# A change to a kernel

A Trainium2 kernel in raw Bass. Each change is traced through the code before it is run; then its result is given, and at the end why.

## The inputs

From the reference program:

~~~python
D_MODEL = 2048
BATCH = 1
SEQ = 256
DEPTH = 2
D_MIX = D_MODEL
ATTN_HEAD_DIM = 64
ATTN_Q_HEADS = (D_MIX // 2) // ATTN_HEAD_DIM
ATTN_KV_HEADS = ATTN_Q_HEADS // 8
ATTN_Q_WIDTH = ATTN_Q_HEADS * ATTN_HEAD_DIM
ATTN_KV_WIDTH = ATTN_KV_HEADS * ATTN_HEAD_DIM
WINDOW = 128
ATTN_BLOCK = WINDOW
ROPE_THETA = 10000.0
HGRN_HEAD_DIM = 128
HGRN_HEADS = (D_MIX // 4) // HGRN_HEAD_DIM
HGRN_WIDTH = HGRN_HEADS * HGRN_HEAD_DIM
MLSTM_HEAD_DIM = 128
MLSTM_HEADS = (D_MIX // 4) // MLSTM_HEAD_DIM
MLSTM_WIDTH = MLSTM_HEADS * MLSTM_HEAD_DIM
MLSTM_CONV = 4
CHUNK = 64
IN_SIZES = (ATTN_Q_WIDTH, ATTN_KV_WIDTH, ATTN_KV_WIDTH,
            HGRN_WIDTH, HGRN_WIDTH, HGRN_WIDTH, HGRN_WIDTH,
            2 * MLSTM_WIDTH, MLSTM_WIDTH, MLSTM_WIDTH, MLSTM_HEADS, MLSTM_HEADS)
IN_DIM = sum(IN_SIZES)
MIX_OUT = ATTN_Q_WIDTH + HGRN_WIDTH + MLSTM_WIDTH
PEER_HEADS = 8
PEER_NKEYS = 128
PEER_EXPERTS = PEER_NKEYS * PEER_NKEYS
PEER_TOPK = 16
PEER_KEY_DIM = 256
TINY = 1e-30
def setup_inputs(seed: int = 0) -> dict:
    key = jax.random.key(seed)
    ks = jax.random.split(key, 17)
    def nrm(k, shape, scale):
        return jax.random.normal(k, shape, jnp.float32) * scale
    return {
        'x': nrm(ks[0], (BATCH, SEQ, D_MODEL), 1.0),
        'norm_mix': 1.0 + nrm(ks[1], (DEPTH, D_MODEL), 0.02),
        'w_in': nrm(ks[2], (DEPTH, D_MODEL, IN_DIM), D_MODEL ** -0.5),
        'w_out': nrm(ks[3], (DEPTH, MIX_OUT, D_MODEL), MIX_OUT ** -0.5),
        'attn_sinks': nrm(ks[4], (DEPTH, ATTN_Q_HEADS), 0.5),
        'hgrn_lb_logits': nrm(ks[5], (DEPTH, HGRN_WIDTH), 0.5),
        'hgrn_out_norm': 1.0 + nrm(ks[6], (DEPTH, HGRN_WIDTH), 0.02),
        'mlstm_conv': nrm(ks[7], (DEPTH, MLSTM_CONV, 2 * MLSTM_WIDTH), MLSTM_CONV ** -0.5),
        'mlstm_i_bias': nrm(ks[8], (DEPTH, MLSTM_HEADS), 0.1),
        'mlstm_f_bias': jnp.linspace(3.0, 6.0, MLSTM_HEADS, dtype=jnp.float32)[None, :]
                        + nrm(ks[9], (DEPTH, MLSTM_HEADS), 0.1),
        'norm_ffn': 1.0 + nrm(ks[10], (DEPTH, D_MODEL), 0.02),
        'peer_query': nrm(ks[11], (DEPTH, D_MODEL, PEER_HEADS * PEER_KEY_DIM), D_MODEL ** -0.5),
        'peer_sub_keys': nrm(ks[12], (DEPTH, 2, PEER_HEADS, PEER_NKEYS, PEER_KEY_DIM // 2),
                             (PEER_KEY_DIM // 2) ** -0.5),
        'peer_u': nrm(ks[13], (DEPTH, PEER_EXPERTS, D_MODEL), D_MODEL ** -0.5),
        'peer_v': nrm(ks[14], (DEPTH, PEER_EXPERTS, D_MODEL), PEER_TOPK ** -0.5),
        'norm_final': 1.0 + nrm(ks[15], (D_MODEL,), 0.02),
    }
def setup_inputs(seed=0):
    import zlib
    import numpy as np
    out = dict(_drawn_inputs(seed))
    spreads = {}
    factors = {'attn_sinks': 4.618,
     'hgrn_out_norm': 3.004,
     'mlstm_i_bias': 22.761,
     'norm_final': 7.534,
     'norm_ffn': 2.808}
    for name, (base, spread) in spreads.items():
        noise = np.random.default_rng([zlib.crc32(name.encode()), seed]).standard_normal(out[name].shape)
        drawn = base * np.exp(spread * noise) if base else spread * noise
        out[name] = jnp.asarray(drawn.astype(out[name].dtype))
    for name, factor in factors.items():
        out[name] = (out[name] * factor).astype(out[name].dtype)
    return out
~~~

## The kernel

This version passes the check below. Parts that the changes do not touch are left out, as marked.

~~~python
from contextlib import ExitStack
import numpy as np
import concourse.bass as bass
from concourse import mybir
ALU = mybir.AluOpType
ACT = mybir.ActivationFunctionType
F32 = mybir.dt.float32
F32R = mybir.dt.float32r
U32 = mybir.dt.uint32
I32 = mybir.dt.int32
AX_X = mybir.AxisListType.X
P = 128
SEQ, D, DEPTH = 256, 2048, 2
NB = SEQ // P
NC = D // P
# ... lines 16 to 19 left out
HEADS, NKEYS, TOPK = 8, 128, 16
EXPERTS = NKEYS * NKEYS
FLOOR = 2.0 ** -60
COLS = dict(qa=0, ka=1024, va=1152, qh=1280, fh=1792, ih=2304, gh=2816, qkm=3328, vm=4352, om=4864, gates=5376)
# ... lines 24 to 33 left out
QPIECES = HEADS // 2 * QP
# ... lines 35 to 41 left out
RING = 4
VECTOR_ROWS = TOPK // 2
U_ROWS = GROUPS * TOPK + VECTOR_ROWS
V_ROWS = GROUPS * TOPK - VECTOR_ROWS
U_TURNS, V_TURNS = U_ROWS // RING - 1, V_ROWS // RING
# ... lines 47 to 49 left out
for _name, _n in (("ident", P), ("causal", P), ("levels", NL * P), ("window", 2 * P), ("cos", NB * 32),
                  ("sin", NB * 32), ("pick", NH * P), ("iota", TOPK)):
# ... lines 52 to 54 left out
def constants():
# ... lines 56 to 74 left out
    put("iota", np.arange(TOPK)[None, :])
    return c
class Signal:
    def __init__(self, sem, per_layer, start=0):
        self.sem, self.per_layer, self.start = sem, per_layer, start
    def upto(self, layer, n):
        return layer * self.per_layer + (n + self.start)
def trunk(nc, x, norm_mix, w_in, w_out, attn_sinks, hgrn_lb_logits, hgrn_out_norm, mlstm_conv, mlstm_i_bias,
          mlstm_f_bias, norm_ffn, peer_query, peer_sub_keys, peer_u, peer_v, norm_final, consts, out):
    with ExitStack() as ctx:
        def sb(name, shape, dt=F32):
            return ctx.enter_context(nc.sbuf_tensor(name, shape, dt))
        def signal(name, per_layer, start=0):
            return Signal(ctx.enter_context(nc.semaphore(name)), per_layer, start)
# ... lines 89 to 95 left out
        keysT = sb("keysT", [P, 2 * HEADS, NKEYS])
        gain = sb("gain", [P, D])
        work = sb("work", [P, 4 * NC * 256])
        PS = ctx.enter_context(nc.psum_tensor("PS", [P, 8, 512], F32))
        ones = sb("ones", [P, P])
        diag = sb("diag", [P, RING, P])
# ... lines 102 to 114 left out
        rstd = sb("rstd", [P, NB])
# ... lines 116 to 124 left out
        layer_base = sb("layer_base", [P, 1])
        idx_u = [sb(f"idx_u{b}", [P, TOPK], U32) for b in range(NB)]
# ... lines 127 to 130 left out
        tops = sb("tops", [P, TOPK])
        gsum = sb("gsum", [P, 2])
        def const(name):
            a, b = CONST[name]
            return cst[:, a:b]
        ident = const("ident")
# ... lines 137 to 151 left out
        hgain = keysT[:, 0:4, :].rearrange("p a n -> p (a n)").unsqueeze(1)
# ... lines 153 to 167 left out
        urow = [region(i * D, D) for i in range(RING)]
        vrow = [region((RING + i) * D, D) for i in range(RING)]
# ... lines 170 to 173 left out
        first_raw = region(RING * D, QP * D).rearrange("p (c n) -> p c n", c=NC)
# ... lines 175 to 178 left out
        topif = tk[:, 64:96].rearrange("p (s k) -> p s k", s=2)
        sel = tk[:, 96:112].bitcast(U32)
        selhl = tk[:, 112:144].bitcast(U32).rearrange("p (s k) -> p s k", s=2)
        selhlf = tk[:, 144:176].rearrange("p (s k) -> p s k", s=2)
        selidx = tk[:, 176:208].rearrange("p (s k) -> p s k", s=2)
        idxf = tk[:, 208:224]
        texp = tk[:, 224:240]
        left = tk[:, 240:496].rearrange("p (s n) -> p s n", s=2)
        cand = tk[:, 496:752]
        cand2 = tk[:, 752:1008]
        hot = tk[:, 1008:1520].rearrange("p (s k j) -> p s k j", s=2, k=TOPK)
        def u_turn(l, g, k):
            first = g == 0 and k < RING
            return (l * U_TURNS + g * (TOPK // RING) + k // RING + (1 if first else 0)) * 16
# ... lines 193 to 207 left out
        def bank(i, n=1):
# ... lines 209 to 229 left out
        sumsq_ready = signal("sumsq_ready", 3, start=1)
        var_ready = signal("var_ready", 3, start=1)
        std_ready = signal("std_ready", 3, start=1)
# ... lines 233 to 286 left out
        first_turned = signal("first_turned", NB)
        first_taken = signal("first_taken", NB)
        first_keyed = signal("first_keyed", NB)
        keys_turned = signal("keys_turned", 4)
        keys_taken = signal("keys_taken", 4)
        query_done = signal("query_done", QPIECES, start=1)
        query_taken = signal("query_taken", QTAKES)
        keyed = signal("keyed", HEADS - 1, start=1)
# ... lines 295 to 300 stand in the diff
        second_u_loaded = [signal(f"second_u_loaded{i}", 16) for i in range(RING)]
        v_loaded = [signal(f"v_loaded{i}", V_TURNS * 16) for i in range(RING)]
        u_free = signal("u_free", U_ROWS, start=RING)
        v_free = signal("v_free", V_ROWS, start=RING)
        dotted = signal("dotted", GROUPS)
        gelued = signal("gelued", GROUPS)
        act_ready = signal("act_ready", GROUPS)
        diag_ready = signal("diag_ready", V_ROWS)
# ... lines 309 to 318 left out
        def _(sp):
# ... lines 320 to 323 left out
            for l in range(DEPTH):
                def load_piece(p):
# ... lines 326 to 333 left out
                    if j == KV:
                        g = COLS["gates"]
                        sp.dma_start(dst[:, :, m:n], src[:, :, g:g + 2 * NH]).then_inc(raw_loaded[p % RAWS].sem, 16)
                stop_until(sp, "sp", vidx_ready.sem, vidx_ready.upto(l, 0))
                sp.dma_start(gain[:].unsqueeze(1), layer_of(norm_mix, l).partition_broadcast(P)).then_inc(gain_loaded.sem, 16)
# ... lines 339 to 359 left out
                sp.dma_start(ffn_gain.unsqueeze(1), layer_of(norm_ffn, l).partition_broadcast(P)).then_inc(gain_loaded.sem, 16)
# ... lines 361 to 376 left out
            for b, n, part in ((0, 2, slice(0, D)), (1, 4, slice(0, D // 2)), (1, 6, slice(D // 2, D))):
# ... lines 378 to 381 left out
        def _(pe):
            for s in (pieces_used, query_done, keyed):
# ... lines 384 to 391 left out
            def turn_mix(l, f):
                g, b = mix_tile(f)
                if l > 0 and f == 0:
                    pe.wait_ge(top_taken.sem, top_taken.upto(l, 0))
# ... lines 396 to 399 left out
            def products(dst, left, right, first, last):
                for i, (a, b) in enumerate(((0, 0), (0, 1), (1, 0))):
                    mm = pe.matmul(dst, left[a], right[b], start=(first and i == 0), stop=(last and i == 2))
                return mm
            def project(l, p):
# ... lines 405 to 410 left out
                for i in range(QC):
                    c = QC * q + i
                    first, last = c == 0, c == NC - 1
                    if name in ("fh", "qh", "qkm0", "qkm1"):
                        d = dst.rearrange("p b (m t) -> p (b m) t", m=2)
                        for m in range(4):
                            mm = products(d[:, m, :], [x[:, i, m * P:(m + 1) * P] for x in w], [x[:, c, :] for x in h],
                                          first and m % 2 == 0, last and m % 2 == 1)
                    else:
                        for b in range(NB):
                            mm = products(dst[:, b, 0:n], [x[:, c, b * P:(b + 1) * P] for x in h], [x[:, i, :] for x in w], first, last)
                mm.then_inc(pieces_used.sem, 1)
            for l in range(DEPTH):
# ... lines 424 to 428 left out
                def level(i):
                    if i == NL:
                        pe.wait_ge(level_taken.sem, level_taken.upto(l, NL))
                        d = bank(4, 2).rearrange("p (b h t) -> p b h t", h=NH, b=NB)
                        for h in range(NH):
                            for b in range(NB):
                                r = slice(b * P, (b + 1) * P)
# ... lines 436 to 473 left out
                def scores(n):
# ... lines 475 to 482 left out
                    for i in range(nh):
                        h = h0 + i
                        r = slice(DH * (h % 2), DH * (h % 2) + DH)
# ... lines 486 to 631 left out
                            mm = pe.matmul(PS[:, 2 + b, 0:256], ht[x][:, c, b * P:(b + 1) * P], first_w[c // (NC // 2)][y][:, c % (NC // 2), :],
                                           start=(c == 0 and (x, y) == (0, 0)), stop=(c == NC - 1 and (x, y) == (1, 0)))
                    return mm
                def turn_first(b):
                    pe.wait_ge(first_natural.sem, first_natural.upto(l, b + 1))
                    for s in range(2):
                        t = pe.transpose(PS[:, 6, s * SEQ + b * P:s * SEQ + (b + 1) * P],
                                         qp_odd[:, (2 * b + s) * P:(2 * b + s + 1) * P], ident)
# ... lines 640 to 647 stand in the diff
                    mm.then_inc(first_keyed.sem, 1)
                def query_odd(s):
                    pe.wait_ge(wq_lo_ready.sem, wq_lo_ready.upto(l, 3 + s))
                    for i in range(NC // 2):
                        c = NC // 2 * s + i
                        for m in range(2):
                            mm = products(q_out[:, 2 + m, :], [x[:, i, m * P:(m + 1) * P] for x in first_w[s]], [x[:, c, :] for x in ht],
                                          c == 0 and m == 0, c == NC - 1 and m == 1)
                    mm.then_inc(query_done.sem, 1)
                def query(i, q):
# ... lines 658 to 664 left out
                    mm.then_inc(query_done.sem, 1)
                def key_scores(h, r, takes):
                    pe.wait_ge(query_taken.sem, query_taken.upto(l, takes))
                    pe.wait_ge(top_taken.sem, top_taken.upto(l, h * NB))
# ... lines 669 to 674 left out
                def sum_rows(h, b, k, last=False):
# ... lines 676 to 680 left out
                    pe.wait_ge(v_loaded[n % RING].sem, (l * V_TURNS + g * (TOPK // RING) + n // RING) * 16 + 16)
                    for j in range(4):
                        mm = pe.matmul(PS[:, j, :], diag[:, n % RING, :], vrow[n % RING][:, j * 512:(j + 1) * 512],
# ... lines 684 to 703 left out
                first_block(1, range(2, NC // 2), every).then_inc(query_done.sem, 1)
                pe.wait_ge(turned_dve.sem, turned_dve.upto(l, 16 + NB * NO))
                first_block(1, range(NC // 2, NC), every).then_inc(query_done.sem, 1)
# ... lines 707 to 736 left out
        def _(act):
# ... lines 738 to 744 left out
            def round_piece(l, p):
# ... lines 746 to 748 left out
                elif p == 0:
                    act.wait_ge(query_done.sem, query_done.upto(l, 0))
# ... lines 751 to 757 left out
            act.activation(hn[:, 0, :], xs[:, 0, :], ACT.Square, accum_out=ss[:, 0:1]).then_inc(sumsq_ready.sem, 1)
            act.wait_ge(var_ready.sem, 1)
            act.activation(rms[:], ss[:], ACT.Sqrt).then_inc(std_ready.sem, 1)
            round_piece(0, 0)
            take_mix(0, range(8))
            for l in range(DEPTH):
# ... lines 764 to 768 left out
                def drain(j):
                    round_to(4 * j + 6)
                    act.wait_ge(pieces_used.sem, pieces_used.upto(l, 4 * (j + 1)))
                    name = SLABS[j][0]
                    p = pair(j)
                    pt = p.rearrange("p b (m t) -> p (b m) t", m=2)
                    if name == "fh":
                        act.activation(cum, pt, ACT.Sigmoid)
                        a = act.activation(kk, pt, ACT.Sigmoid, scale=-1.0)
                    elif name == "qh":
                        a = act.activation(silq, pt, ACT.Silu)
                    elif name in ("qa0", "qa1"):
                        c = 512 * int(name[2])
                        a = act.activation(qraw[:, :, c:c + 512], p, ACT.Copy)
                    elif name == "kv":
                        act.activation(gnat[:], p[:, :, 256:256 + 2 * NH], ACT.Copy)
                        a = act.activation(kvraw, p[:, :, 0:256], ACT.Copy)
                    elif name in ("qkm0", "qkm1"):
                        m = 4 * int(name[3])
                        a = act.activation(cin[:, m:m + 4, :], pt, ACT.Copy)
                    elif name == "ih":
                        a = act.activation(vh, p, ACT.Copy)
                    elif name == "vm":
                        a = act.activation(vaug[:, :, :, 0:P], p.rearrange("p b (h n) -> p b h n", h=NH), ACT.Copy)
                    elif name == "gh":
                        a = act.activation(gsilu, p, ACT.Silu)
                    else:
                        a = act.activation(om_sig, p, ACT.Sigmoid)
                    a.then_inc(drained.sem, 1)
# ... lines 798 to 890 left out
                def round_first(j):
                    r, s = j // 2, j % 2
                    if r == 0:
                        for q in range(2 * s, 2 * s + 2):
                            act.wait_ge(first_loaded[q].sem, first_loaded[q].upto(l, 16))
                        act.wait_ge(pieces_used.sem, pieces_used.upto(l, PIECES - 2 + s))
                    else:
                        act.wait_ge(query_done.sem, query_done.upto(l, j - 1))
                    act.activation(hi[s][:].rearrange("p (c n) -> p c n", c=NC // 2).bitcast(F32R),
                                   first_raw[:, s * NC // 2:(s + 1) * NC // 2, 256 * r:256 * (r + 1)], ACT.Copy).then_inc(wq_hi_ready.sem, 1)
                def round_query(i, q):
                    act.wait_ge(wq_loaded.sem, wq_loaded.upto(l, 16 * (QP * i + q + 1)))
                    act.wait_ge(query_done.sem, query_done.upto(l, QP * i + QP + q - 1))
# ... lines 904 to 919 left out
                def take_natural(b):
                    act.activation(qp_odd[:, b * SEQ:(b + 1) * SEQ], PS[:, 2 + b, 0:SEQ], ACT.Copy).then_inc(first_natural.sem, 1)
                def take_first(b):
                    act.wait_ge(first_turned.sem, first_turned.upto(l, b + 1))
                    q, t = (x.rearrange("p (s t) -> p s t", s=2)[:, :, b * P:(b + 1) * P] for x in (qpT[0], bank(6)))
                    act.activation(q, t, ACT.Copy).then_inc(first_taken.sem, 1)
# ... lines 926 to 932 left out
                round_first(0)
                take_slab(2)
                round_first(1)
                act.wait_ge(pieces_used.sem, pieces_used.upto(l, PIECES))
                take_block(NO - 1, 0)
                act.wait_ge(last_taken.sem, last_taken.upto(l, 1))
                square_block(NO - 1, 0)
                act.wait_ge(first_done.sem, first_done.upto(l, 1))
                take_natural(0)
                take_block(NO - 1, 1)
                take_first(0)
# ... lines 944 to 954 stand in the diff
                def take_query(i):
                    act.wait_ge(query_done.sem, query_done.upto(l, QP * i + 2 * QP))
                    act.activation(qpT[0], bank(6), ACT.Copy)
                    act.activation(qpT[1], bank(7), ACT.Copy).then_inc(query_taken.sem, 1)
                def gate_exp(h, b):
                    act.wait_ge(tops_ready.sem, l * GROUPS + h * NB + b + 1)
                    act.activation(texp, tops[:], ACT.Exp, bias=gsum[:, 0:1], scale=rstd[:, b:b + 1], accum_out=gsum[:, 1:2]).then_inc(gate_exped.sem, 1)
                def gelu(h, b):
                    act.wait_ge(dotted.sem, l * GROUPS + h * NB + b + 1)
                    act.activation(act_k[:, b, :], pre[:, b, :], ACT.Gelu, scale=rstd[:, b:b + 1]).then_inc(gelued.sem, 1)
                def diagonals(h, b, ks, last=False):
                    g = h * NB + b
                    if ks[0] == 0:
                        act.wait_ge(act_ready.sem, l * GROUPS + g + 1)
                    for k in ks:
                        n = k // 2 if last else k
                        act.wait_ge(v_free.sem, v_free.upto(l, g * TOPK + n - RING + 1))
                        act.activation(diag[:, n % RING, :], ident, ACT.Copy, scale=act_k[:, b, k:k + 1]).then_inc(diag_ready.sem, 1)
                def act_head(h, r, i=None):
# ... lines 974 to 984 left out
                    if i is not None and r == 0:
                        round_query(i, 1)
                    diagonals(h, 1, range(2, 8))
                    gate_exp(h + 1, 1)
                    diagonals(h, 1, range(8, 12))
                    if i is not None and r == 0:
                        round_query(i, 2)
# ... lines 992 to 998 stand in the diff
                with act.Fori(0, HEADS // 2 - 1) as i:
                    for r in range(2):
                        act_head(2 * i + r, r, i)
                act_head(HEADS - 2, 0)
                diagonals(HEADS - 1, 0, range(8))
                if l + 1 < DEPTH:
                    round_piece(l + 1, 0)
# ... lines 1006 to 1010 left out
                act.activation(hn[:, 0, :], xs[:, 0, :], ACT.Square, accum_out=ss[:, 0:1]).then_inc(sumsq_ready.sem, 1)
                act.wait_ge(var_ready.sem, var_ready.upto(l, 2))
                act.activation(rms[:, 0:1], ss[:, 0:1], ACT.Sqrt).then_inc(std_ready.sem, 1)
# ... lines 1014 to 1016 left out
                for o in range(NO):
                    cols = slice(o * 512, (o + 1) * 512)
                    act.wait_ge(x1_final.sem, x1_final.upto(l, o + 1))
                    a = act.activation(hn[:, 1, cols], xs[:, 1, cols], ACT.Square, accum_out=ssq[:, 1, o:o + 1])
                a.then_inc(sumsq_ready.sem, 1)
                act.wait_ge(var_ready.sem, var_ready.upto(l, 3))
                act.activation(rms[:, 1:2], ss[:, 1:2], ACT.Sqrt).then_inc(std_ready.sem, 1)
# ... lines 1024 to 1027 left out
        def _(pool):
            tables = {"u": peer_u.rearrange("l e d -> (l e) d"), "v": peer_v.rearrange("l e d -> (l e) d")}
            for l in range(DEPTH):
                def row(table, idx, dst, free, count, loaded):
                    stop_until(pool, "pool", free.sem, free.upto(l, count))
                    pool.indirect_dma_start(out=dst, out_offset=None, in_=tables[table],
                                            in_offset=bass.IndirectOffsetOnAxis(ap=idx, axis=0)).then_inc(loaded.sem, 16)
                def fetch_u(h, b, k):
                    g = h * NB + b
                    if k == 0:
                        pool.wait_ge(idx_ready.sem, idx_ready.upto(l, g + 1))
                    row("u", idx_u[b][:, k:k + 1], urow[k % RING], u_free, g * TOPK + k - RING + 1, u_loaded[k % RING])
                def fetch_v(h, b, k):
                    g = h * NB + b
                    if k == 0:
                        pool.wait_ge(vidx_ready.sem, vidx_ready.upto(l, g + 1))
                    row("v", idx_v[b][:, k:k + 1], vrow[k % RING], v_free, g * TOPK + k - RING + 1, v_loaded[k % RING])
                def fetch_last(k):
                    n, i = k // 2, k // 2 % RING
                    if k == 0:
                        pool.wait_ge(vidx_ready.sem, vidx_ready.upto(l, GROUPS))
                    if k % 2 == 0:
# ... lines 1050 to 1060 stand in the diff
                for k in range(RING):
                    row("v", idx_v[0][:, k:k + 1], vrow[k], u_free, RING + k + 1, v_loaded[k])
                for k in range(3 * RING, TOPK):
                    fetch_u(0, 0, k)
                for k in range(TOPK):
                    fetch_u(0, 1, k)
                    if k >= RING:
                        fetch_v(0, 0, k)
                with pool.Fori(0, HEADS - 1) as h:
                    for k in range(TOPK):
                        fetch_u(h + 1, 0, k)
                        fetch_v(h, 1, k)
                    for k in range(TOPK):
                        fetch_u(h + 1, 1, k)
# ... lines 1075 to 1078 left out
        def _(dve):
            def bc(ap, shape):
                return ap.to_broadcast(shape)
            for s in (u_free, v_free, gain_used, wq_lo_ready, small_used, top_taken, vidx_ready, sum_taken):
                dve.sem_inc(s.sem, s.start)
            dve.memset(ones[:], 1.0)
            dve.memset(layer_base[:], 0.0)
# ... lines 1086 to 1097 left out
            dve.tensor_tensor(lbt[:, 0, :], z[:, 0, :], z[:, 1, :], ALU.add)
# ... lines 1099 to 1101 left out
            for i in range(DEPTH):
                dve.tensor_tensor(lbt[:, 2 + i, :], z[:, i, :], lbt[:, 1, :], ALU.mult)
            dve.drain()
            dve.tensor_tensor(lbt[:, 0, :], lbt[:, 2, :], lbt[:, 3, :], ALU.add)
# ... lines 1106 to 1109 left out
            dve.tensor_scalar(lb_all[:, 1], z, -1.0, 1.0, ALU.mult, ALU.add)
            dve.drain()
            def variance(b, stage):
                dve.wait_ge(sumsq_ready.sem, stage)
                if b is not None and b == 1:
                    dve.tensor_reduce(ss[:, 1:2], ssq[:, 1:2, :], AX_X, ALU.add)
                    dve.drain()
                cols = slice(0, NB) if b is None else slice(b, b + 1)
                dve.tensor_scalar(ss[:, cols], ss[:, cols], 1.0 / D, EPS, ALU.mult, ALU.add).then_inc(var_ready.sem, 1)
            def invert(b, stage):
                cols = slice(0, NB) if b is None else slice(b, b + 1)
                dve.wait_ge(std_ready.sem, stage)
                dve.reciprocal(rstd[:, cols], rms[:, cols])
                dve.drain()
            def normalise(l, b):
                dve.wait_ge(gain_loaded.sem, gain_loaded.upto(l, 16))
                n = D // 2 if b == 0 else 512
                for a in range(0, D, n):
                    dve.scalar_tensor_tensor(out=hn[:, b, a:a + n], in0=xs[:, b, a:a + n], scalar=rstd[:, b:b + 1], in1=gain[:, a:a + n],
                                             op0=ALU.mult, op1=ALU.mult).then_inc(normed.sem, 1)
# ... lines 1130 to 1146 left out
            dve.tensor_tensor_reduce(hn[:, 1, :], xs[:, 1, :], xs[:, 1, :], 1.0, 0.0, ALU.mult, ALU.add, ss[:, 1:2])
            dve.drain()
            variance(None, 1)
            invert(None, 1)
# ... lines 1151 to 1155 left out
            for l in range(DEPTH):
# ... lines 1157 to 1165 left out
                dve.tensor_scalar(sinks8[:], sinks[:, 0, :], DH ** 0.5, None, ALU.mult)
# ... lines 1167 to 1173 left out
                dve.tensor_tensor(kk, kk, bc(lb[:, 1, :].unsqueeze(2), [P, NH, SEQ]), ALU.mult)
                for h in range(NH):
                    dve.tensor_scalar(cum[:, h, :], cum[:, h, :], lb[:, 1, h:h + 1], lb[:, 0, h:h + 1], ALU.mult, ALU.add)
# ... lines 1177 to 1184 left out
                dve.tensor_tensor(cum, cum, wts[0], ALU.add)
                dve.drain()
                for h in range(NH):
                    for b in range(NB):
                        r = cum[:, h, b * P:(b + 1) * P]
                        dve.tensor_tensor_scan(r, ones[:], r, 0.0, ALU.mult, ALU.add)
# ... lines 1191 to 1194 left out
                def difference(i):
                    w = wts[i % 2]
                    if i < NL:
                        L = LEVELS[i]
                        (cl, cr), (wl, wr) = halves(cum, L), halves(w, L)
                        m = bc(cl[:, :, L - 1:L], [P, NH * SEQ // (2 * L), L])
                        dve.tensor_tensor(wl, m, cl, ALU.subtract)
                        d = dve.tensor_tensor(wr, cr, m, ALU.subtract)
                    else:
                        d = dve.tensor_tensor(w[:, :, 0:P], bc(cum[:, :, P - 1:P], [P, NH, P]), cum[:, :, 0:P], ALU.subtract)
                    d.then_inc(level_diff.sem, 1)
                def weigh(i):
# ... lines 1207 to 1213 left out
                    else:
                        right, left = ([a[:, :, t] for a in (o, x, w)]
                                       for o, x, t in ((qa_w, silq, slice(P, SEQ)), (kk_w, kk, slice(0, P))))
                    dve.tensor_tensor(*right, ALU.mult)
                    dve.tensor_tensor(*left, ALU.mult).then_inc(level_ops.sem, 1)
                def take_level(i):
                    stop_until(dve, "dve", level_scored.sem, level_scored.upto(l, i + 1))
                    o = hsc[:, 0:2].rearrange("p b h t -> p (b h t)")
                    if i < NL:
# ... lines 1223 to 1225 left out
                        m = m.bitcast(I32).unsqueeze(1).to_broadcast([P, NB * NH, n, L])
                        o = o.rearrange("p (x g u) -> p x g u", x=NB * NH, u=2 * L)[:, :, :, L:2 * L]
                        d = PS[:, 4 + i % 2, :].rearrange("p (x g u) -> p x g u", x=NB * NH, u=L)
                    else:
                        m = ident.bitcast(I32).unsqueeze(1).to_broadcast([P, NB * NH, P])
# ... lines 1231 to 1241 left out
                for i in range(NL + 1):
# ... lines 1243 to 1248 left out
                    if i == NL - 1:
                        dve.wait_ge(drained.sem, drained.upto(l, 3))
                        dve.tensor_tensor(gnat[:], gnat[:], bc(gate_bias[:], [P, NB, 2 * NH]), ALU.add).then_inc(gates_nat.sem, 1)
                take_level(NL)
                split_to(LEVEL_STEP[NL] + 3)
                cs = [const(n).rearrange("p (b f) -> p b f", b=NB).unsqueeze(2) for n in ("cos", "sin")]
                def rotate(x1, x2, r1, r2, n, tmp, pieces=0):
                    cos, sin = (bc(c, [P, NB, n, 32]) for c in cs)
                    dve.tensor_tensor(r1, x1, cos, ALU.mult)
                    dve.tensor_tensor(tmp, x2, sin, ALU.mult)
                    dve.tensor_tensor(r2, x2, cos, ALU.mult)
# ... lines 1260 to 1263 left out
                    dve.tensor_tensor(tmp, x1, sin, ALU.mult)
                    dve.drain()
                    dve.tensor_tensor(r2, r2, tmp, ALU.add)
# ... lines 1267 to 1275 left out
                dve.tensor_tensor_scan(R[5], ones[0:NH, 0:1].to_broadcast([NH, SEQ]), R[1], 0.0, ALU.mult, ALU.add)
# ... lines 1277 to 1281 left out
                dve.scalar_tensor_tensor(out=R[4], in0=R[5], scalar=-1.0, in1=R[3], op0=ALU.mult, op1=ALU.subtract)
# ... lines 1283 to 1292 left out
                for i in range(2):
                    split_to(22 + i)
                    dve.wait_ge(drained.sem, drained.upto(l, 4 + i))
                    hs = slice(8 * i, 8 * i + 8)
# ... lines 1297 to 1304 left out
                def soft(n):
                    b, h0, nh = BATCHES[n]
                    hs = slice(h0, h0 + nh)
# ... lines 1308 to 1311 left out
                    m = const("window")[:, 0:2 * P] if b == 1 else const("window")[:, P:2 * P]
                    pr = probs.rearrange("p (h s) -> p h s", h=nh)
                    for r in range(2):
                        dve.tensor_tensor(pr.rearrange("p (j r) s -> p r j s", r=2)[:, r],
                                          PS[:, 6 + r, :].rearrange("p (j s) -> p j s", j=nh // 2),
                                          bc(m.unsqueeze(1), [P, nh // 2, (b + 1) * P]), ALU.add)
                    dve.drain()
                    dve.tensor_reduce(mx[:, b, hs], pr, AX_X, ALU.max)
# ... lines 1320 to 1322 left out
                    dve.tensor_scalar(nmx[:, b, hs], mx[:, b, hs], -DH ** -0.5, None, ALU.mult)
                    dve.drain()
                    dve.tensor_tensor(esink[:, b, hs], nmx[:, b, hs], sinks[:, 0, hs], ALU.add)
                    dve.drain().then_inc(masked.sem, 1)
                def take_probs(n):
                    b, h0, nh = BATCHES[n]
                    hs = slice(h0, h0 + nh)
                    split_to(27 + 2 * n)
                    dve.wait_ge(exped.sem, exped.upto(l, n + 1))
                    dve.tensor_tensor(rinv[:, b, hs], rowsum[:, b, hs], esink[:, b, hs], ALU.add)
# ... lines 1333 to 1336 left out
                    dve.tensor_tensor(pr, pr, bc(rinv[:, b, hs].unsqueeze(2), [P, nh, (b + 1) * P]), ALU.mult
# ... lines 1338 to 1343 left out
                def convolve(i):
# ... lines 1345 to 1348 left out
                    for j in range(CONV):
                        s = CONV - 1 - j
                        for m in tiles:
                            w = conv_w[:, j, m:m + 1]
                            if j == 0:
                                dve.tensor_scalar(cout[:, m, s:], cin[:, m, 0:SEQ - s], w, None, ALU.mult)
                            else:
                                dve.scalar_tensor_tensor(out=cout[:, m, s:], in0=cin[:, m, 0:SEQ - s], scalar=w,
                                                         in1=cout[:, m, s:], op0=ALU.mult, op1=ALU.add)
# ... lines 1358 to 1378 left out
                for a in (0, SEQ):
                    dve.tensor_tensor(mw[:, :, a:a + P], mw[:, :, a:a + P], bc(const("causal").unsqueeze(1), [P, NH, P]), ALU.mult)
                dve.drain()
                for i in range(2):
# ... lines 1383 to 1385 left out
                    for j in range(2):
                        dve.scalar_tensor_tensor(out=mp[:, 2 * i + j, :], in0=PS[:, base + j, 0:SEQ + P], scalar=P ** -0.5,
                                                 in1=mw[:, 2 * i + j, :], op0=ALU.mult, op1=ALU.mult)
# ... lines 1389 to 1394 left out
                dve.scalar_tensor_tensor(out=dn, in0=dn, scalar=-1.0, in1=dn, op0=ALU.mult, op1=ALU.max)
# ... lines 1396 to 1401 left out
                for b in range(NB):
                    dve.tensor_tensor(ym[:, b, :].rearrange("p (k i n) -> p k i n", k=2, i=2), weighted[:, 2 * b:2 * b + 2, :, 0:P],
                                      bc(den[:, b, :].rearrange("p (k i) -> p k i", i=2).unsqueeze(3), [P, 2, 2, P]), ALU.mult)
# ... lines 1405 to 1407 left out
                dve.tensor_tensor(gsilu, gsilu, bc(hgain, [P, NB, 512]), ALU.mult)
                split_to(44)
                dve.wait_ge(hgrn_sq.sem, hgrn_sq.upto(l, 1))
                dve.tensor_reduce(hss[:], osq, AX_X, ALU.add)
                dve.drain()
                dve.tensor_scalar(hss[:], hss[:], 1.0 / P, EPS, ALU.mult, ALU.add).then_inc(hgrn_var.sem, 1)
# ... lines 1414 to 1427 left out
                dve.tensor_tensor(yh.rearrange("p b (h n) -> p b h n", h=NH), PS[:, 4:6, :].rearrange("p b (h n) -> p b h n", h=NH),
                                  bc(hss[:].unsqueeze(3), [P, NB, NH, P]), ALU.mult)
                dve.drain()
                dve.tensor_tensor(yh, yh, gsilu, ALU.mult)
# ... lines 1432 to 1436 left out
                dve.tensor_tensor(ym, ym, om_sig, ALU.mult)
# ... lines 1438 to 1453 left out
                def take_out(o):
                    cols = slice(o * 512, (o + 1) * 512)
                    dve.wait_ge(pieces_used.sem, pieces_used.upto(l, 4 * (NS + o + 1)))
                    dve.tensor_tensor(xs[:, :, cols], xs[:, :, cols], pair(NS + o), ALU.add).then_inc(out_taken.sem, 1)
                    dve.drain()
                    dve.wait_ge(gain_loaded.sem, gain_loaded.upto(l, 32))
                    dve.tensor_tensor(hn[:, :, cols], xs[:, :, cols], bc(ffn_gain[:, cols].unsqueeze(1), [P, NB, 512]),
                                      ALU.mult).then_inc(slab_ready.sem, 1)
                def take_last(b):
                    cols = slice((NO - 1) * 512, D)
                    dve.tensor_tensor(xs[:, b, cols], xs[:, b, cols], pair(NS + NO - 1)[:, b, :], ALU.add).then_inc(last_taken.sem, 1)
                    dve.drain()
                    dve.tensor_tensor(hn[:, b, cols], xs[:, b, cols], ffn_gain[:, cols], ALU.mult).then_inc(last_ready.sem, 1)
# ... lines 1467 to 1489 left out
                def mean_square():
                    dve.wait_ge(sumsq_ready.sem, sumsq_ready.upto(l, 1))
                    dve.tensor_reduce(ss[:], ssq[:], AX_X, ALU.add)
                    dve.drain()
                    dve.tensor_scalar(ss[:], ss[:], 1.0 / D, EPS, ALU.mult, ALU.add).then_inc(var_ready.sem, 1)
                def top16(vals, idx, src, spare):
                    dve.max(vals[:, 0:8], src)
                    dve.drain()
                    dve.max_index(idx[:, 0:8], vals[:, 0:8], src)
                    dve.match_replace(spare, vals[:, 0:8], src, -3.0e38)
# ... lines 1500 to 1502 left out
                    dve.max_index(idx[:, 8:16], vals[:, 8:16], spare)
# ... lines 1504 to 1506 left out
                def choose_first(h, b, first=False):
                    if first:
                        dve.wait_ge(first_keyed.sem, first_keyed.upto(l, b + 1))
                    elif b == 0:
                        dve.wait_ge(keyed.sem, keyed.upto(l, h))
                    top_keys(b, 0)
                def choose_second(h, b):
                    top_keys(b, 1)
                    dve.drain().then_inc(top_taken.sem, 1)
                    dve.tensor_tensor(cand.rearrange("p (i j) -> p i j", i=TOPK), bc(topv[:, 0, :].unsqueeze(2), k3),
# ... lines 1517 to 1529 stand in the diff
                    dve.tensor_scalar(selhl[:, 1, :], sel, 15, None, ALU.bitwise_and)
                    dve.drain()
                    dve.tensor_copy(selhlf, selhl)
                    dve.drain()
                    for s in range(2):
                        dve.tensor_tensor(hot[:, s], bc(selhlf[:, s, :].unsqueeze(2), k3),
                                          bc(const("iota").unsqueeze(1), k3), ALU.is_equal)
                    dve.drain()
                    for s in range(2):
                        dve.tensor_tensor(hot[:, s], hot[:, s], bc(topif[:, s, :].unsqueeze(1), k3), ALU.mult)
                    dve.drain()
                def choose_rows(h, b):
                    dve.tensor_reduce(selidx, hot, AX_X, ALU.add)
                    dve.drain()
                    dve.scalar_tensor_tensor(out=idxf, in0=selidx[:, 0, :], scalar=float(NKEYS), in1=selidx[:, 1, :],
                                             op0=ALU.mult, op1=ALU.add)
# ... lines 1546 to 1562 stand in the diff
                    g = h * NB + b
                    for k in ks:
                        if g == 0 and RING <= k < 2 * RING:
                            dve.wait_ge(second_u_loaded[k % RING].sem, second_u_loaded[k % RING].upto(l, 16))
                            r = vrow[k % RING]
                        else:
                            dve.wait_ge(u_loaded[k % RING].sem, u_turn(l, g, k))
                            r = urow[k % RING]
                        dve.tensor_tensor_reduce(r, r, hn[:, b, :], 1.0, 0.0, ALU.mult, ALU.add, pre[:, b, k:k + 1]
                                                 ).then_inc(u_free.sem, 1)
                def dots_between(h, b, k, hc, bc_, *first):
                    dots(h, b, [k])
                    choose_first(hc, bc_, *first)
# ... lines 1576 to 1582 stand in the diff
                    choose_rows(hc, bc_)
                def activate(h, b):
                    dve.drain().then_inc(dotted.sem, 1)
                    dve.wait_ge(gelued.sem, l * GROUPS + h * NB + b + 1)
                    dve.tensor_tensor(act_k[:, b, :], act_k[:, b, :], gate[:, b, :], ALU.mult).then_inc(act_ready.sem, 1)
                def take_sum(h, b):
                    dve.wait_ge(v_free.sem, v_free.upto(l, (h * NB + b + 1) * TOPK))
                    dve.tensor_tensor(xs[:, b, :], xs[:, b, :], bank(0, 4), ALU.add)
                    return dve.drain().then_inc(sum_taken.sem, 1)
                def take_last_sum():
                    dve.wait_ge(v_free.sem, v_free.upto(l, V_ROWS))
                    for o in range(NO):
                        r = xs[:, NB - 1, o * 512:(o + 1) * 512]
                        dve.tensor_tensor(r, r, bank(o), ALU.add).then_inc(x1_final.sem, 1)
                    dve.drain().then_inc(sum_taken.sem, 1)
                def add_row(n):
                    dve.wait_ge(u_loaded[n % RING].sem, u_turn(l, GROUPS, n))
                    r = xs[:, NB - 1, :]
                    dve.scalar_tensor_tensor(out=r, in0=urow[n % RING], scalar=act_k[:, NB - 1, 2 * n + 1:2 * n + 2], in1=r,
                                             op0=ALU.mult, op1=ALU.add)
                    dve.drain().then_inc(u_free.sem, 1)
                def dve_head(h, r, i=None):
                    dots(h, 1, range(0, 2))
                    if i is not None:
                        split_query(i, 3 * r)
                    dots(h, 1, range(2, 7))
                    dots_between(h, 1, 7, h + 1, 0)
                    v_indices(h, 1)
                    dots(h, 1, range(12, TOPK))
                    activate(h, 1)
                    take_sum(h, 0)
                    dots(h + 1, 0, range(0, 2))
                    if i is not None and r == 0:
                        split_query(i, 1)
                    dots(h + 1, 0, range(2, 5))
                    dots_between(h + 1, 0, 5, h + 1, 1)
                    v_indices(h + 1, 0)
                    dots(h + 1, 0, range(10, 13))
                    if i is not None and r == 0:
                        split_query(i, 2)
# ... lines 1623 to 1634 stand in the diff
                        dve_head(2 * i + r, r, i)
                dve_head(HEADS - 2, 0)
                v_indices(HEADS - 1, 1)
                dots(HEADS - 1, 1, range(8))
                if l + 1 < DEPTH:
                    split_piece(l + 1, 0)
                dots(HEADS - 1, 1, range(8, TOPK))
                activate(HEADS - 1, 1)
                take_sum(HEADS - 1, 0)
                dve.drain().then_inc(x0_final.sem, 1)
                dve.tensor_scalar(layer_base[:], layer_base[:], float(EXPERTS), None, ALU.add)
                add_row(0)
                add_row(1)
                variance(0, sumsq_ready.upto(l, 2))
                add_row(2)
                invert(0, std_ready.upto(l, 2))
# ... lines 1651 to 1663 left out
                variance(1, sumsq_ready.upto(l, 3))
                invert(1, std_ready.upto(l, 3))
# ... lines 1666 to 1687 left out
~~~

## The check

Each version is built for the chip and then run in the instruction-level simulator with its race detector on. The run must end, and the outputs must be finite and agree with the reference within bounds. A version can fail by a data race, a semaphore race, a deadlock, NaN or inf, wrong values, a read of memory that it has not written, or a refusal by the build. The simulator fills memory that was never written with NaN and refuses most reads of bytes that still belong to an earlier tile.

## Change 1, to the kernel above

~~~diff
--- before.py
+++ after.py
@@ -295,6 +295,7 @@
         top_taken = signal("top_taken", GROUPS, start=1)
         tops_ready = signal("tops_ready", GROUPS)
         gate_exped = signal("gate_exped", GROUPS)
+        eight_ready = signal("eight_ready", 1)
         idx_ready = signal("idx_ready", GROUPS)
         vidx_ready = signal("vidx_ready", GROUPS, start=1)
         u_loaded = [signal(f"u_loaded{i}", U_TURNS * 16) for i in range(RING)]
@@ -640,8 +641,7 @@
                     t.then_inc(first_turned.sem, 1)
                 def key_first(b):
                     pe.wait_ge(first_taken.sem, first_taken.upto(l, b + 1))
-                    if b == 0:
-                        pe.wait_ge(top_taken.sem, top_taken.upto(l, 0))
+                    pe.wait_ge(top_taken.sem, top_taken.upto(l, b))
                     for s in range(2):
                         mm = pe.matmul(PS[:, 5, (2 * b + s) * P:(2 * b + s + 1) * P], qpT[0][:, s * SEQ + b * P:s * SEQ + (b + 1) * P],
                                        keysT[:, s * HEADS, :], start=True, stop=True)
@@ -944,11 +944,12 @@
                 act.wait_ge(last_taken.sem, last_taken.upto(l, 2))
                 square_block(NO - 1, 1).then_inc(sumsq_ready.sem, 1)
                 round_first(2)
+                act.wait_ge(query_done.sem, query_done.upto(l, 2))
+                take_natural(1)
+                round_first(3)
+                take_first(1)
                 act.wait_ge(var_ready.sem, var_ready.upto(l, 1))
                 act.activation(rms[:], ss[:], ACT.Sqrt).then_inc(std_ready.sem, 1)
-                act.wait_ge(query_done.sem, query_done.upto(l, 2))
-                take_natural(1)
-                take_first(1)
                 def take_odd():
                     act.wait_ge(query_done.sem, query_done.upto(l, 4))
                     act.activation(qpT[1], bank(7), ACT.Copy).then_inc(query_taken.sem, 1)
@@ -992,7 +993,6 @@
                     diagonals(h, 1, range(12, TOPK))
                     gelu(h + 1, 0)
                 gate_exp(0, 0)
-                round_first(3)
                 take_odd()
                 gate_exp(0, 1)
                 gelu(0, 0)
@@ -1050,11 +1050,13 @@
                         row("v", idx_v[NB - 1][:, k:k + 1], vrow[i], v_free, LAST_V + n - RING + 1, v_loaded[i])
                     else:
                         row("v", idx_v[NB - 1][:, k:k + 1], urow[i], u_free, GROUPS * TOPK + n - RING + 1, u_loaded[i])
+                pool.wait_ge(eight_ready.sem, eight_ready.upto(l, 1))
                 for k in range(RING):
-                    fetch_u(0, 0, k)
+                    row("u", idx_u[0][:, k:k + 1], urow[k], u_free, k - RING + 1, u_loaded[k])
                 stop_until(pool, "pool", wq_lo_ready.sem, wq_lo_ready.upto(l, QP))
                 for k in range(RING, 2 * RING):
                     row("u", idx_u[0][:, k:k + 1], vrow[k % RING], v_free, k - 2 * RING + 1, second_u_loaded[k % RING])
+                pool.wait_ge(idx_ready.sem, idx_ready.upto(l, 1))
                 for k in range(2 * RING, 3 * RING):
                     row("u", idx_u[0][:, k:k + 1], urow[k % RING], u_free, k - 2 * RING + 1, u_loaded[k % RING])
                 pool.wait_ge(vidx_ready.sem, vidx_ready.upto(l, 1))
@@ -1517,13 +1519,9 @@
                                       bc(topv[:, 1, :].unsqueeze(1), k3), ALU.add)
                     dve.tensor_copy(topif, topi)
                     dve.drain()
-                def choose_pairs(h, b, first=False):
-                    if first and b == 0:
-                        mean_square()
+                def choose_pairs(h, b):
                     top16(tops[:], sel, cand, cand2)
                     dve.drain()
-                    if first and b == 0:
-                        invert(None, std_ready.upto(l, 1))
                     dve.tensor_scalar(gsum[:, 0:1], tops[:, 0:1], rstd[:, b:b + 1], -1.0, ALU.mult, ALU.mult).then_inc(tops_ready.sem, 1)
                 def choose_halves(h, b):
                     dve.tensor_scalar(selhl[:, 0, :], sel, 4, None, ALU.logical_shift_right)
@@ -1546,17 +1544,54 @@
                     dve.drain()
                     dve.tensor_scalar(idx_u[b][:], idxf, layer_base[:, 0:1], None, ALU.add)
                     dve.drain().then_inc(idx_ready.sem, 1)
+                    gates(h, b)
+                def eight(n):
+                    ks = slice(8 * n, 8 * n + 8)
+                    k8 = [P, 8, TOPK]
+                    dve.tensor_scalar(selhl[:, 0, ks], sel[:, ks], 4, None, ALU.logical_shift_right)
+                    dve.tensor_scalar(selhl[:, 1, ks], sel[:, ks], 15, None, ALU.bitwise_and)
+                    dve.drain()
+                    dve.tensor_copy(selhlf[:, :, ks], selhl[:, :, ks])
+                    dve.drain()
+                    for s in range(2):
+                        dve.tensor_tensor(hot[:, s, ks], bc(selhlf[:, s, ks].unsqueeze(2), k8),
+                                          bc(const("iota").unsqueeze(1), k8), ALU.is_equal)
+                    dve.drain()
+                    for s in range(2):
+                        dve.tensor_tensor(hot[:, s, ks], hot[:, s, ks], bc(topif[:, s, :].unsqueeze(1), k8), ALU.mult)
+                    dve.drain()
+                    dve.tensor_reduce(selidx[:, :, ks], hot[:, :, ks], AX_X, ALU.add)
+                    dve.drain()
+                    dve.scalar_tensor_tensor(out=idxf[:, ks], in0=selidx[:, 0, ks], scalar=float(NKEYS), in1=selidx[:, 1, ks],
+                                             op0=ALU.mult, op1=ALU.add)
+                    dve.drain()
+                    dve.tensor_scalar(idx_u[0][:, ks], idxf[:, ks], layer_base[:, 0:1], None, ALU.add)
+                    return dve.drain()
+                def gates(h, b):
                     dve.wait_ge(gate_exped.sem, l * GROUPS + h * NB + b + 1)
                     dve.reciprocal(gsum[:, 1:2], gsum[:, 1:2])
                     dve.drain()
                     dve.tensor_scalar(gate[:, b, :], texp, gsum[:, 1:2], None, ALU.mult)
                     dve.drain()
-                def choose(h, b, first=False):
-                    choose_first(h, b, first)
-                    choose_second(h, b)
-                    choose_pairs(h, b, first)
-                    choose_halves(h, b)
-                    choose_rows(h, b)
+                def choose_early():
+                    choose_first(0, 0, True)
+                    choose_second(0, 0)
+                    dve.max(tops[:, 0:8], cand)
+                    dve.drain()
+                    dve.max_index(sel[:, 0:8], tops[:, 0:8], cand)
+                    dve.drain()
+                    dve.wait_ge(sumsq_ready.sem, sumsq_ready.upto(l, 1))
+                    eight(0).then_inc(eight_ready.sem, 1)
+                    dve.match_replace(cand2, tops[:, 0:8], cand, -3.0e38)
+                    dve.drain()
+                    dve.max(tops[:, 8:16], cand2)
+                    dve.drain()
+                    dve.max_index(sel[:, 8:16], tops[:, 8:16], cand2)
+                    dve.drain()
+                    eight(1).then_inc(idx_ready.sem, 1)
+                    mean_square()
+                    invert(None, std_ready.upto(l, 1))
+                    dve.tensor_scalar(gsum[:, 0:1], tops[:, 0:1], rstd[:, 0:1], -1.0, ALU.mult, ALU.mult).then_inc(tops_ready.sem, 1)
                 def v_indices(h, b):
                     dve.tensor_copy(idx_v[b][:], idx_u[b][:]).then_inc(vidx_ready.sem, 1)
                 def dots(h, b, ks):
@@ -1576,7 +1611,7 @@
                     dots(h, b, [k + 1])
                     choose_second(hc, bc_)
                     dots(h, b, [k + 2])
-                    choose_pairs(hc, bc_, *first)
+                    choose_pairs(hc, bc_)
                     dots(h, b, [k + 3])
                     choose_halves(hc, bc_)
                     dots(h, b, [k + 4])
@@ -1623,12 +1658,14 @@
                     dots(h + 1, 0, range(13, TOPK))
                     activate(h + 1, 0)
                     take_sum(h, 1)
-                choose(0, 0, first=True)
+                choose_early()
                 v_indices(0, 0)
                 split_first(2)
+                gates(0, 0)
+                dots(0, 0, [0])
                 split_first(3)
-                dots_between(0, 0, 0, 0, 1, True)
-                dots(0, 0, range(5, TOPK))
+                dots_between(0, 0, 1, 0, 1, True)
+                dots(0, 0, range(6, TOPK))
                 activate(0, 0)
                 for i in range(HEADS // 2 - 1):
                     for r in range(2):
~~~

### Trace

1. The hunks, in order.
- New semaphore `eight_ready`, one increment per layer.
- PE `key_first`: the wait on `top_taken` becomes `upto(l, b)` for both blocks (PSUM bank 5).
- ScalarE: the Sqrt of `ss` into `rms` moves behind `take_natural(1)`, `round_first(3)` and `take_first(1)`.
- ScalarE: the old `round_first(3)` after `gate_exp(0, 0)` is removed.
- Pool: the first four u rows wait on `eight_ready` instead of `idx_ready`. The `idx_ready` wait moves in front of rows 8 to 11.
- VectorE `choose_pairs` loses `mean_square()` and `invert`.
- VectorE: new `eight`, `gates` and `choose_early` (`sel`, `selhl`, `selhlf`, `hot`, `selidx`, `idxf`, `idx_u[0]`, `tops`, `cand`, `cand2`, `gsum`).
- `dots_between` drops `first` for `choose_pairs`.
- VectorE prologue: `choose_early()`, `v_indices`, `split_first(2)`, `gates(0, 0)`, `dots(0, 0, [0])`, `split_first(3)`, `dots_between` from k = 1, dots 6 to 15.

2. `top_taken` counts. It has `GROUPS` = 16 per layer and start 1. In layer 0 `key_first(0)` waits for 1, the preamble `sem_inc`. `key_first(1)` now waits for 2, given by `dve.drain().then_inc(top_taken.sem, 1)` in `choose_second(0, 0)`. In layer 1 the values are 17 and 18. `choose_second(0, 0)` needs only `first_keyed` = 1, which PE gives at `key_first(0)`, so no cycle arises.

3. Why bank 5 needs that wait. Formerly `choose_second(0, 0)` was followed by `mean_square()` and `invert`, whose Sqrt stood ahead of `take_first(1)`. So `first_taken` = 2 implied that VectorE had finished reading the block-0 scores. That chain is gone now that Sqrt moves later. The Trainium skill, PSUM — Partial Sum Buffer, states that two engines on one bank × quadrant collide even at disjoint columns. `key_first(1)` writes `PS[:, 5, 256:512]`, and the new wait for `top_taken` = 2 follows the drain behind `top_keys(0, 1)`. The matmul is therefore held until those reads are done.

4. Can the moved Sqrt deadlock? ScalarE order: `square_block(NO - 1, 1)` (`sumsq_ready` reaches `upto(l, 1)` = 2), `round_first(2)`, `take_natural(1)`, `round_first(3)`, `take_first(1)`, Sqrt. `round_first(3)` has j = 3, so it waits for `query_done.upto(l, 2)`, the value ScalarE has just passed. `take_first(1)` needs `turn_first(1)`, which needs `first_natural` = 2 from `take_natural(1)`. VectorE meanwhile blocks in `invert` until Sqrt and gives no `wq_lo_ready` for `split_first(2)`. If PE issued `query_odd(0)` ahead of `turn_first(1)`, a cycle would form. In the passing code Sqrt came before `take_natural(1)`, so that order is not excluded by it. The PE call order at lines 707 to 736 is left out. The printed part shows the two `first_block(1, ...)` increments (`query_done` to `upto(l, 2)`) needing only `turned_dve`, not `split_first(2)`.

5. `round_first(3)` moved earlier. It writes `hi[1]`, last read by `first_block(1, range(NC // 2, NC), ...)`, and its own wait on `query_done.upto(l, 2)` is that matmul's increment. It reads `first_raw[:, 8:16, 256:512]`, loaded before `round_first(1)` waited on `first_loaded[2]` and `[3]`. The `wq_hi_ready` increments stay in the order j = 0, 1, 2, 3, so the counts VectorE waits for keep their meaning.

6. The first four gathers overwrite `urow[0..3]`, `work` offsets 0 to 4·D. Old guard: `idx_ready`, which came after `mean_square` and `invert`, that is after ScalarE's squares and Sqrt. New guard: `eight_ready`, preceded by `dve.wait_ge(sumsq_ready.sem, sumsq_ready.upto(l, 1))`, so ScalarE's last `square_block` is still complete before the DMA starts. The Sqrt touches only `rms` and `ss`. `take_natural(1)`, `round_first(3)` and `take_first(1)` were not ordered before the old `idx_ready` either, since they followed Sqrt on ScalarE. The `u_free` argument is `k - RING + 1`, giving `upto` = 1 to 4 in layer 0, the same as `fetch_u(0, 0, k)` with g = 0. The new chain covers everything the old one did except Sqrt.

7. Rows 4 to 7 go into `vrow`, which overlaps `first_raw` (`region(RING * D, ...)`). They wait for `wq_lo_ready.upto(l, QP)`, which the unchanged line ties to the splits. VectorE still issues `split_first(2)` and `split_first(3)` ahead of its wait on `second_u_loaded` at k = 4. `dots(0, 0, [0])` between them needs only `u_loaded[0]` = `u_turn(0, 0, 0)` = 16, issued in step 6. `round_first(3)` precedes `split_first(3)` through `wq_hi_ready`, so the read of `first_raw` ends before the overwrite.

8. `idx_u[0]` by halves. `eight(0)` writes columns 0 to 7 and increments `eight_ready` on a drain. Pool reads columns 0 to 7 after that wait. `eight(1)` writes columns 8 to 15 (bytes 32 to 63), disjoint from the columns being gathered. Pool reads columns 8 to 11 only after `pool.wait_ge(idx_ready.sem, idx_ready.upto(l, 1))`. `idx_ready` still gets one increment for group 0 and fifteen from `choose_rows`, 16 in all. In layer 1 the previous layer's gathers from `idx_u[0]` had landed, since its dots waited on every `u_loaded`. `eight_ready` is waited at 1, then 2.

9. Same-engine hazards in the new VectorE code. The Trainium skill, VectorE: DVE Perf Modes, warns that back-to-back ops give no safe read-after-write. In `eight` a `dve.drain()` stands between each writer and reader: shifts, copy, `is_equal`, multiply, reduce, combine, add. In `choose_early`, `max`, `max_index`, `match_replace` and the second `max` are each separated from their consumers by drains. `cand` and `topif` are drained at the end of `choose_second`. `v_indices(0, 0)` reads `idx_u[0]` after the drain of `eight(1)`.

10. Shapes and values. `hot[:, s, ks]` is [P, 8, 16], matching `k8`. The reduce takes `hot[:, :, ks]` [P, 2, 8, 16] into `selidx[:, :, ks]` [P, 2, 8]. All operands are SBUF from partition 0, with 4-byte types. The index is `selidx0 * 128 + selidx1 + layer_base`, as in `choose_rows`. The second half searches `cand2` as `top16` searches `spare`.

11. `gsum`, `texp`, `rstd`. `gsum[:, 0:1]` is written after `invert`, whose drain covers `rstd`, and increments `tops_ready` to 1 (17 in layer 1). ScalarE reaches `gate_exp(0, 0)` right after Sqrt. `gates(0, 0)` waits for `gate_exped` = 1 and reads `texp` and `gsum[:, 1:2]`. `choose_pairs(0, 1)` overwrites `tops` only later, after that wait and a drain. `choose_rows` still calls `gates` for the other fifteen groups.

12. Dots of group 0: k = 0, then 1 to 5 in `dots_between`, then 6 to 15, sixteen `u_free` increments in order. k = 4 to 7 use `vrow`. Pool's rows 8 to 11 wait for `u_free` = 5 to 8, dots 0 to 3. `choose_first(0, 1, True)` after dot 1 needs `first_keyed` = 2, available from steps 2 and 4.

13. Weighing. The printed lines show no fault: counts agree, and each removed wait has a replacement. The riskiest new access is the early gather into `urow`, closed by the `sumsq_ready` wait ahead of `eight(0).then_inc(eight_ready.sem, 1)`. Next comes the bank-5 write, closed by `top_taken.upto(l, b)`. The residual risk is the unprinted PE order of step 4. The version is expected to pass.

Verdict before the run: it passes the check (chance of passing: 70 in 100).

### Result

The version passed the check. It also gave the right result on a Trainium2 chip.

## Why change 1 passed

A near version failed with a data race:

~~~text
PsumBankConflict: PSUM bank conflict (core 0): PE WRITE(PS) and the earlier DVE READ(PS) both use PSUM bank 5, partitions 0-31, and nothing orders them: the earlier instruction is DVE instruction #346 and engine PE is only synchronized with DVE instructions through #338.
Prior Instruction I-12270 : DVE MatchReplace out=[dt.float32@gain_set+880:[[2048, 128], [1, 128]]] in=[dt.float32@gain_set+528:[[2048, 128], [1, 8]], dt.float32@PS_set+2688:[[4096, 128], [1, 128]]] imm_value=-3e+38 
[cut]
~~~

From that version to this one:

~~~diff
--- before.py
+++ after.py
@@ -642,6 +642,5 @@
                 def key_first(b):
                     pe.wait_ge(first_taken.sem, first_taken.upto(l, b + 1))
-                    if b == 0:
-                        pe.wait_ge(top_taken.sem, top_taken.upto(l, 0))
+                    pe.wait_ge(top_taken.sem, top_taken.upto(l, b))
                     for s in range(2):
                         mm = pe.matmul(PS[:, 5, (2 * b + s) * P:(2 * b + s + 1) * P], qpT[0][:, s * SEQ + b * P:s * SEQ + (b + 1) * P],
~~~

The weakest place is PSUM bank 5. `key_first(b)` writes `PS[:, 5, (2 * b + s) * P:(2 * b + s + 1) * P]`, columns 0 to 255 for block 0 and 256 to 511 for block 1, while VectorE reads the block-0 scores in `top_keys(0, 0)` and `top_keys(0, 1)`.

The kernel before the change also has `if b == 0:`. There it was protected by a chain: `choose_second(0, 0)` drained, `mean_square()` raised `var_ready`, ScalarE waited for it before Sqrt, and `take_first(1)` came after Sqrt. The change puts `take_first(1)` ahead of the `var_ready` wait and cuts that chain.

`pe.wait_ge(top_taken.sem, top_taken.upto(l, b))` replaces it. For b = 1 the value is 2 in layer 0 and 18 in layer 1, given by `dve.drain().then_inc(top_taken.sem, 1)` behind `top_keys(0, 1)`.

The near version kept `if b == 0:`. Its message names a PE write and the MatchReplace I-12270 on bank 5, with PE synchronized only through #338 and not #346. The read offset 2688 = 5 × 512 + 128 is columns 128 to 255, block 0 with s = 1. The message is cut before it names the PE write; the one line that differs changes only the wait ahead of the bank-5 matmuls of `key_first(1)`, since b = 0 waits for `upto(l, 0)` in both versions. The columns are disjoint, and the Trainium skill, PSUM — Partial Sum Buffer, states that two engines on one bank and quadrant collide even so; the message agrees.

The trace in hindsight. Steps 2 and 3 decided it: they found the cut chain through Sqrt and the wait for `top_taken` = 2 that replaces it, the line the near version lacks. Two claims are false. Step 4 says the passing code does not exclude `query_odd(0)` ahead of `turn_first(1)`, but it does: there `split_first(2)` followed the wait on `gate_exped` in `choose_rows(0, 0)`, and `gate_exp(0, 0)` followed `take_first(1)`, so that order would already have deadlocked. Step 6 says the new chain drops only Sqrt, but `round_first(2)` and its wait on `query_done.upto(l, 1)` stood between the `sumsq_ready` increment and Sqrt, so `eight_ready` does not cover them either. Step 4 left open the PE call order of `query_odd(0)` and `turn_first(1)`; the run ended, so no cycle forms there. Step 3 rested on the left-out `top_keys` reading bank 5, which the near version's message supports. Step 6 rested on which left-out buffers share `urow`, step 7 on the left-out `QP` and `split_first`, step 2 on the left-out `GROUPS` = 16. Step 13 ranked the early gather above bank 5; no version without the `sumsq_ready` wait is shown.

To carry over. When a change moves a wait later on one engine, list the orders that ran through it by way of other engines, and check that each later matmul into a PSUM bank still waits for another engine's reads of that bank, even at disjoint columns.
